# A change to a kernel

A Trainium2 kernel in raw Bass. Each change is traced through the code before it is run; then its result is given, and at the end why.

## The inputs

From the reference program:

~~~python
D_MODEL = 1024
BATCH = 1
SEQ = 512
DEPTH = 1
CHUNK = 64
N_META = 16
N_PAD = CHUNK - N_META
EPS = 1e-6
SSD_EXPAND = 2
SSD_D_INNER = SSD_EXPAND * D_MODEL
SSD_HEAD_DIM = 64
SSD_N_HEADS = SSD_D_INNER // SSD_HEAD_DIM
SSD_N_GROUPS = 8
SSD_HEADS_PER_GROUP = SSD_N_HEADS // SSD_N_GROUPS
SSD_D_STATE = 128
SSD_CONV_W = 4
SSD_CONV_DIM = SSD_D_INNER + 2 * SSD_N_GROUPS * SSD_D_STATE
SC_WIDTH = D_MODEL
SC_CONV_W = 3
N_BRANCH = 2
PEER_HEADS = 8
PEER_N_KEYS = 128
PEER_N_EXPERTS = PEER_N_KEYS * PEER_N_KEYS
PEER_D_KEY = 256
PEER_HALF = PEER_D_KEY // 2
PEER_TOPK = 16
PEER_BLOCK = CHUNK
PROJ_SIZES = (
    SSD_D_INNER,
    SSD_D_INNER,
    SSD_N_GROUPS * SSD_D_STATE,
    SSD_N_GROUPS * SSD_D_STATE,
    SSD_N_HEADS,
    SC_WIDTH,
    SC_WIDTH,
    SC_WIDTH,
    N_BRANCH * D_MODEL,
)
PROJ_TOTAL = sum(PROJ_SIZES)
N_HEADS_A = 8
N_KV_A = 2
HEAD_DIM_A = 64
WINDOW = 128
BLOCK = 128
N_HEADS_B = 8
QK_NOPE = 64
QK_ROPE = 32
V_DIM_B = 64
Q_LORA = 256
def setup_inputs(seed=0):
    out = dict(first_inputs(seed))
    for name, value in second_inputs(seed + 1).items():
        if name != "x":
            out[name + "_2"] = value
    return out
def setup_inputs(seed=0):
    import zlib
    import numpy as np
    out = dict(_drawn_inputs(seed))
    spreads = {}
    factors = {'ssd_conv_b': 3.0,
     'ssd_d': 3.41,
     'q_a_norm_2': 8.0,
     'kv_a_norm_2': 5.047,
     'post_norm_mix_2': 10.119,
     'pre_norm_mlp_2': 36.752,
     'post_norm_mlp_2': 52.94,
     'sinks_2': 7.207}
    for name, (base, spread) in spreads.items():
        noise = np.random.default_rng([zlib.crc32(name.encode()), seed]).standard_normal(out[name].shape)
        drawn = base * np.exp(spread * noise) if base else spread * noise
        out[name] = __import__('jax').numpy.asarray(drawn.astype(out[name].dtype))
    for name, factor in factors.items():
        out[name] = (out[name] * factor).astype(out[name].dtype)
    return out
~~~

## The kernel

This version passes the check below. Parts that the changes do not touch are left out, as marked.

~~~python
from collections import namedtuple
from contextlib import ExitStack
import concourse.bass as bass
import numpy as np
from concourse import mybir
F32 = mybir.dt.float32
BF16 = mybir.dt.bfloat16
I32 = mybir.dt.int32
U32 = mybir.dt.uint32
ALU = mybir.AluOpType
ACT = mybir.ActivationFunctionType
AX = mybir.AxisListType.X
ds = bass.ds
P = 128
D = 1024
KD = D // P
S = 512
NT = S // P
TT = 2
TOK = TT * P
META = 16
# ... lines 22 to 28 stand in the diff
HEADS, HDIM, GROUPS, STATE = 32, 64, 8, 128
HPG = HEADS // GROUPS
GW = HPG * HDIM
# ... lines 32 to 40 left out
PH, NKEY, TOPK = 8, 128, 16
SLOTS = PH * TOPK
HA, KVA, DA = 8, 2, 64
# ... lines 44 to 50 left out
class Chain:
    def __init__(self, eng, sem):
        self.eng, self.sem, self.n = eng, sem, 0
# ... lines 54 to 58 left out
    def link(self, ins):
        self.mark(ins)
        self.wait()
# ... lines 62 to 65 left out
def _program(nc, t, out, top):
# ... lines 67 to 72 left out
    def sem(name, keep=False):
# ... lines 74 to 93 left out
    def sbuf(ctx, name, shape, dt=F32):
        return ctx.enter_context(nc.sbuf_tensor(unique(name), shape, dt))
    def psum(ctx, name, shape, dt=F32):
        return ctx.enter_context(nc.psum_tensor(unique(name), shape, dt))
# ... lines 98 to 105 left out
    ident = sbuf(top, "ident", [P, P])
# ... lines 107 to 112 left out
    with nc.Block() as block:
        @block.gpsimd
        def _(pool):
            pool.memset(ident[:], 0.0).then_inc(const_init, 1)
# ... lines 117 to 139 left out
    block = top.enter_context(nc.Block())
# ... lines 141 to 143 left out
    def norm_turn(tag, src, gain, dst, off, load=None, meta=None, row_gain_dram=None, keep=None, turn=True,
                  bg=None, ahead=(), constants=(), ready=None):
        n_tiles = src.shape[1]
        with ExitStack() as ctx:
# ... lines 148 to 153 left out
            scale = sbuf(ctx, tag + "scale", [P, n_tiles + 1])
# ... lines 155 to 212 left out
            def _(dve):
                enter(dve)
                chain = Chain(dve, step)
                for n, (x, y, i, rows) in enumerate(parts):
# ... lines 217 to 224 left out
                    else:
                        dve.tensor_scalar(y, x, scale[0:rows, i:i + 1], None, ALU.mult).then_inc(scaled, 1)
# ... lines 227 to 292 left out
    h = sbuf(top, "h", [P, NT, D])
    part_h = [h[:, i * TT:(i + 1) * TT, :] for i in range(2)]
# ... lines 295 to 301 stand in the diff
        uT = sbuf(first, "uT", [P, KD, L])
# ... lines 303 to 313 left out
        state = sbuf(first, "state", [P, INNER])
# ... lines 315 to 319 left out
        def block_one(half, buffers, lend, bg, plans):
            M = 0 if half else META
# ... lines 322 to 325 left out
            with ExitStack() as ctx:
                z = sbuf(ctx, "z", [P, TT, INNER])
                with ExitStack() as mixed:
                    xs = sbuf(mixed, "xs", [P, TT, INNER])
                    cf = sbuf(mixed, "cf", [P, GROUPS, M + TOK])
                    dt = sbuf(mixed, "dt", [P, TT + 1, HEADS])
# ... lines 332 to 338 stand in the diff
                            conv, carry, buffers, half, bg, (small_in, 16 * SMALL_LOADS))
                    end_stage()
                    plan()
                    scan(frame, (ident, identb, upper, ones, hidden, eps),
                         z, xs, xs_meta, bt, bt_meta, bf, cf, dt, state, small.head_rows, half, bg)
                    end_stage()
                with ExitStack() as mixed:
                    yT = sbuf(mixed, "yT", [P, INNER // P, TOK])
                    plan()
                    merge(frame, ident, uT, z, yT, tiles_of(z[:]), tiles_of(u1[:]), part_h[half], small, half, bg)
# ... lines 349 to 355 stand in the diff
                end_stage()
                plan()
                route(frame, slab_loader, ident, xT, slab, chosen[half], weight[half],
                      state, small.count, bg, [f[2] for f in first], chosen_ready)
                end_stage()
        free = h[:].rearrange("p m d -> p (m d)")
# ... lines 362 to 368 stand in the diff
        block_one(1, [uT[:, i, 0:META + TOK - SC_TAPS + 1] for i in range(7)],
                  (part_h[1], tiles_of(u1[:])), bg, PLAN_ONE + (UNITS,))
# ... lines 371 to 374 left out
    def block_two(half, seen, now, plans):
# ... lines 376 to 384 left out
        with ExitStack() as ctx:
# ... lines 386 to 389 left out
            with ExitStack() as heads:
                qaT = sbuf(heads, "qaT", [P, WA // P, TOK])
                with ExitStack() as part:
                    xT = sbuf(part, "xT", [P, KD, TOK])
                    slab = [sbuf(part, f"in2_slab{i}", [P, KD, SLAB]) for i in range(2)]
# ... lines 395 to 417 left out
        with ExitStack() as ctx:
            y = sbuf(ctx, "mlp_y", [P, TT, D])
            xT = sbuf(ctx, "mlp_xT", [P, KD, TOK])
            slab = [sbuf(ctx, f"mlp_slab{i}", [P, KD, SLAB]) for i in range(2)]
# ... lines 422 to 436 left out
def project(frame, slab_loader, ident, uT, z, xs, xs_meta, bt, bt_meta, bf, cf, dt, constants, carry,
            buffers, half, bg, constants_in):
    nc, t, sem, sbuf, psum, block, enter, leave, leave_sync = frame
    M = 0 if half else META
    W = M + TOK
    A = META + TOK if half else 0
    CONV = 4 * KD
    w_in = t["w_in"][0]
    with ExitStack() as ctx:
        slab = [sbuf(ctx, f"in_slab{i}", [P, KD, SLAB]) for i in range(2)]
# ... lines 447 to 450 left out
        bank = [psum(ctx, f"product{i}", [P, 512]) for i in range(4)]
# ... lines 452 to 457 left out
        product, pre_ready = sem("product_done"), sem("conv_in_ready")
# ... lines 459 to 466 left out
        def _(sp):
            enter(sp)
            for s in range(2):
                sp.dma_start(slab[s][:], w3[:, :, O_XS + s * SLAB:O_XS + (s + 1) * SLAB]).then_inc(landed[s], 16)
# ... lines 471 to 475 left out
        def _(pe):
# ... lines 477 to 500 left out
            for m in range(TT + (M > 0)):
                rows = P if m < TT else META
                at = A + M + m * P if m < TT else 0
# ... lines 504 to 508 left out
            for s in range(INNER // SLAB):
                pe.wait_ge(landed[s % 2], 16 * (CONV // 8 + s // 2 + 1))
                for m in range(TT):
# ... lines 512 to 514 left out
                    at = A + M + m * P
# ... lines 516 to 523 left out
        def _(act):
# ... lines 525 to 534 left out
            def drain(n):
# ... lines 536 to 540 left out
                act.activation(dst[:, :, c:c + P], turned[n % 2][:, 0:TT, :], ACT.Copy).then_inc(turn_used, 1)
            for n in range(CONV + 3):
                if n < CONV:
# ... lines 544 to 551 left out
                    act.activation(pre[n % 2][:, CONV_TAPS - 1:], bank[n % 4][:, 0:W], ACT.Copy).then_inc(pre_ready, 1)
# ... lines 553 to 559 left out
            for n in range(INNER // SLAB * TT):
                s, m = n // TT, n % TT
                act.wait_ge(product, CONV + 2 * (n + 1))
                act.activation(z[:, m, s * SLAB:(s + 1) * SLAB], bank[n % 4][:], ACT.Silu).then_inc(z_used, 1)
# ... lines 564 to 567 left out
        def _(dve):
# ... lines 569 to 571 left out
                for b in pre:
                    dve.memset(b[:, 0:CONV_TAPS - 1], 0.0).then_inc(cleared, 1)
# ... lines 574 to 580 stand in the diff
                    ins = dve.scalar_tensor_tensor(a, b[:, k:k + W], taps[:, n, k:k + 1], a, ALU.mult, ALU.add)
                    if k < CONV_TAPS - 1:
# ... lines 583 to 592 left out
def scan(frame, consts, z, xs, xs_meta, bt, bt_meta, bf, cf, dt, state, rows, half, bg):
    nc, t, sem, sbuf, psum, block, enter, leave, leave_sync = frame
    ident, identb, upper, ones, hidden, eps = consts
    M = 0 if half else META
    C = TT + (M > 0)
    N = GROUPS * TT
    SETS = 1 + (M > 0)
    QUAD = 4
    QW = QUAD * GW
    FIRST = GROUPS if M else 0
    with ExitStack() as ctx:
# ... lines 604 to 613 left out
        xend = sbuf(ctx, "xend", [P, 2, QW])
        decay = [sbuf(ctx, f"decay{i}", [P, HPG, P]) for i in range(2)]
        mixer = [sbuf(ctx, f"mixer{i}", [P, HPG, P]) for i in range(2)]
        y = sbuf(ctx, "y", [P, GW])
        square = sbuf(ctx, "y_square", [P, GW])
# ... lines 619 to 629 stand in the diff
            sem(x) for x in ("dt_ready", "adt_ready", "sums_done", "left_ready", "exps_ready"))
        staged, seg_done, decay_done, mixer_ready, off_done, yo_done, state_done, y_ready = (
            sem(x) for x in ("staged", "seg_done", "decay_done", "mixer_ready", "off_done", "yo_done",
                             "state_done", "y_ready"))
# ... lines 634 to 647 left out
        def _(act):
            enter(act)
            for n, (x, y_) in enumerate(each(soft[1], soft[2])):
                act.wait_ge(abs_ready, n + 1)
                act.activation(y_, x, ACT.Exp, scale=-1.0).then_inc(exp_ready, 1)
# ... lines 653 to 670 left out
            for q in range(N + 2):
                if q < N:
                    c, g = q // GROUPS, q % GROUPS
                    act.wait_ge(seg_done, q + 1)
                    if q >= 2:
                        act.wait_ge(mixer_ready, q - 1)
                    for h in range(HPG):
                        ins = act.activation(decay[q % 2][:, h, :], seg[q % 2][:, h, :], ACT.Exp,
                                             bias=nacum[:, c, g * HPG + h:g * HPG + h + 1])
# ... lines 680 to 687 stand in the diff
        @block.vector
        def _(dve):
# ... lines 690 to 722 left out
            if M:
                dve.tensor_copy(totals[0:META, TT], v[0:META, TT]).then_inc(totals_ready, 1)
# ... lines 725 to 729 left out
            if M:
                x = heads(xs_meta[:, :], HDIM)
                chain.link(dve.tensor_tensor(x, x, per_head(soft[0][0:META, TT, :], HDIM), ALU.mult))
                dve.tensor_tensor(x, x, per_head(to_end[0:META, TT, :], HDIM), ALU.mult).then_inc(meta_ready, 1)
            def stage(quad):
# ... lines 735 to 738 left out
                d, e = heads(xdt[:, quad % 2, :], HDIM), heads(xend[:, quad % 2, :], HDIM)
                chain.link(dve.tensor_tensor(d, x, per_head(soft[0][:, c, h], HDIM), ALU.mult))
                chain.mark(dve.tensor_tensor(e, d, per_head(to_end[:, c, h], HDIM), ALU.mult))
                dve.tensor_tensor(x, x, per_head(rows[:, 2, h], HDIM), ALU.mult).then_inc(staged, 1)
# ... lines 743 to 749 stand in the diff
                dve.wait_ge(yo_done, q + 1)
                if q:
# ... lines 752 to 759 left out
            for q in range(N + 1):
                if q < N:
                    c, g = q // GROUPS, q % GROUPS
                    h, w = slice(g * HPG, (g + 1) * HPG), slice(g * GW, (g + 1) * GW)
                    dve.wait_ge(decay_done, q + 1)
# ... lines 765 to 783 stand in the diff
                dve.tensor_tensor(heads(z[:, c, :], GW), heads(z[:, c, :], GW),
                                  per_head(scale[:, c * GROUPS:(c + 1) * GROUPS], GW), ALU.mult)
# ... lines 786 to 789 left out
        def _(pe):
# ... lines 791 to 798 left out
            def begin(q):
# ... lines 800 to 808 stand in the diff
                    a = adt[:, c, g * HPG + h:g * HPG + h + 1].to_broadcast([P, P])
                    ins = pe.matmul(seg[q % 2][:, h, :], a, upper[:], start=False, stop=h == HPG - 1,
                                    skip_group_check=True)
                ins.then_inc(seg_done, 1)
# ... lines 813 to 815 left out
                pe.wait_ge(meta_ready, 1)
# ... lines 817 to 823 stand in the diff
            def inside(q):
                pe.wait_ge(mixer_ready, q + 1)
                for h in range(HPG):
                    ins = pe.matmul(yo[q % 2][:, 0, h * HDIM:(h + 1) * HDIM], mixer[q % 2][:, h, :],
# ... lines 828 to 855 stand in the diff
        self.landed = [sem(f"rows_landed{i}", keep=True) for i in range(self.RING)]
# ... lines 857 to 865 stand in the diff
        return half, section % 2 == 0, section // 2, at
    def by_tensor(self, n):
        return sum(1 for x in self.tensor_units if x < n)
    def by_vector(self, n):
        return n - self.by_tensor(n)
    def row(self, n):
        return self.rows[:, n % self.RING, :]
    def start(self, half, u, h, chosen, weight, ready):
# ... lines 874 to 876 left out
        def _(pool):
            for n in range(half * UNITS, (half + 1) * UNITS):
                _, dot, m, at = self.place(n)
# ... lines 880 to 882 left out
                if before in self.tensor_units:
                    pool.wait_ge(self.pe_used, self.by_tensor(before + 1))
                elif before >= 0:
                    pool.wait_ge(self.rows_used, self.by_vector(before + 1))
                pool.indirect_dma_start(
                    out=self.row(n), out_offset=None, in_=self.tables[0 if dot else 1],
# ... lines 889 to 918 stand in the diff
            dots = half * UNITS + (2 * m + 1) * SLOTS
            if dots > self.goal:
                break
            act.wait_ge(self.rows_used, self.by_vector(dots))
            act.activation(self.coef[:, m, :], self.coef[:, m, :], ACT.Gelu).then_inc(self.gelu_ready, 1)
            self.active += 1
    def use(self, dve, n):
        for n in range(self.done, min(self.done + n, self.goal)):
            half, dot, m, at = self.place(n)
            u, h, weight = self.halves[half]
            if dot:
                self._dot(dve, n, u[:, m, :], self.coef[:, m, at:at + 1])
            else:
                if at == 0:
                    dve.wait_ge(self.gelu_ready, half * TT + m + 1)
                    dve.tensor_tensor(self.coef[:, m, :], self.coef[:, m, :], weight[:, m, :],
                                      ALU.mult).then_inc(self.coef_ready, 1)
                    dve.wait_ge(self.coef_ready, half * TT + m + 1)
                if n not in self.tensor_units:
                    turn = self.by_vector(n) - self.by_vector(n - at)
                    self._add(dve, n, turn, (u if turn % 2 else h)[:, m, :], self.coef[:, m, at:at + 1])
                if at == SLOTS - 1:
                    self._sum_up(dve, n + 1, u[:, m, :], h[:, m, :])
            self.done = n + 1
# ... lines 943 to 946 left out
    def _add(self, dve, n, turn, o, coef):
        dve.wait_ge(self.landed[n % self.RING], 16 * (n // self.RING + 1))
        dve.wait_ge(self.rows_used, self.by_vector(n) - 1)
        if turn == 1:
            dve.tensor_scalar(o, self.row(n), coef, None, ALU.mult).then_inc(self.rows_used, 1)
        else:
            dve.scalar_tensor_tensor(o, self.row(n), coef, o, ALU.mult, ALU.add).then_inc(self.rows_used, 1)
    def _sum_up(self, dve, end, u, h):
        shared = self.by_tensor(end) > self.by_tensor(end - SLOTS)
        dve.wait_ge(self.rows_used, self.by_vector(end))
# ... lines 957 to 963 stand in the diff
                ins = dve.tensor_tensor(o, o, self.total[side][:], ALU.add)
        ins.then_inc(self.complete, 1)
    def use_rest(self, dve):
        self.use(dve, self.goal - self.done)
def merge(frame, ident, uT, z, yT, gates, vT, h, small, half, bg):
    nc, t, sem, sbuf, psum, block, enter, leave, leave_sync = frame
# ... lines 970 to 975 left out
    with ExitStack() as ctx:
        slab = [sbuf(ctx, f"mix_slab{i}", [P, KD, SLAB]) for i in range(2)]
# ... lines 978 to 985 left out
        product = sem("mix_product_done")
# ... lines 987 to 1020 left out
        def _(pe):
# ... lines 1022 to 1040 left out
            def tiles(r, lhs, rhs, k_tiles, w, twice=False):
                if r >= 2:
                    wait_drained(pe, r - 2)
                for j in range(2):
                    for k in range(k_tiles):
                        ins = pe.matmul(pair[r % 2][:, j, 0:w], lhs(j, k), rhs(k), start=k == 0, stop=k == k_tiles - 1)
# ... lines 1047 to 1052 stand in the diff
                for q in range(2):
                    conv = (n - CONV) % 3 < 2
                    tiles(r, lambda j, k: slab[n % 2][:, k, (2 * q + j) * P:(2 * q + j + 1) * P],
# ... lines 1056 to 1080 left out
        def _(act):
            enter(act)
            act.sem_inc(gates_used, 4)
            for j in range(KI):
                act.wait_ge(turned_done, j + 1)
                act.activation(yT[:, j, :], turned[j % 4][:, 0, :], ACT.Copy,
                               scale=gain[:, j:j + 1]).then_inc(turned_used, 1)
# ... lines 1088 to 1092 left out
            for s in range(2):
                for q in range(2):
# ... lines 1095 to 1097 left out
                    act.activation(sc[:, 2 * q:2 * q + 2, :], pair[q % 2][:, :, 0:W], ACT.Copy).then_inc(sc_used, 1)
# ... lines 1099 to 1102 left out
        def _(dve):
# ... lines 1104 to 1152 left out
            for n in range(OUT, OUT + 2):
                for m in range(TT):
# ... lines 1155 to 1157 left out
                    if bg:
                        bg.use(dve, BG_MERGE[5])
# ... lines 1160 to 1166 stand in the diff
    w_q = t["peer_w_q"][0].rearrange("(k p) n -> p k n", p=P)
    Q = 2 * PH
    with ExitStack() as ctx:
# ... lines 1170 to 1173 left out
        rest = sbuf(ctx, "score_rest", [P, TT, NKEY])
        best_now = sbuf(ctx, "best_now", [P, TT, TOPK])
# ... lines 1176 to 1181 stand in the diff
        pairs = sbuf(ctx, "pairs", [P, PH, TOPK * TOPK])
        pairs_rest = sbuf(ctx, "pairs_rest", [P, PH, TOPK * TOPK])
# ... lines 1184 to 1198 stand in the diff
            enter(sp)
            sp.dma_start(keys[:], t["peer_sub_keys"][0].rearrange("h j k d -> k (h j) d")).then_inc(keys_in, 16)
            slab_loader(sp, slab, landed, scores_done, 4,
# ... lines 1202 to 1204 left out
        def _(pe):
# ... lines 1206 to 1222 left out
            for i in range(0, 2):
                for j in range(8):
# ... lines 1225 to 1228 left out
                    for k in range(KD):
                        ins = pe.matmul(product[j % 2][:, 0:TOK], slab[j // 4][:, k, c:c + P], uT[:, k, :],
                                        start=k == 0, stop=k == KD - 1)
# ... lines 1232 to 1240 stand in the diff
            enter(act)
            for b in range(Q // 4):
                act.wait_ge(turned_done, b + 1)
                act.activation(keysT[:, 4 * b:4 * b + 4, :], turned[b % 2][:], ACT.Copy).then_inc(turned_used, 1)
            act.sem_inc(q_used, 2)
            act.sem_inc(scores_used, 2)
            def drain_scores(i, j):
                act.wait_ge(scores_done, i * 8 + (j + 1))
                act.wait_ge(searched, i * 8 + (j + 1))
                act.activation(score[j % 2][:], scores[j % 2][:, 0:TT, :], ACT.Copy).then_inc(scores_used, 1)
            for i in range(0, 2):
                for j in range(8):
                    act.wait_ge(product_done, i * 8 + (j + 1))
                    act.wait_ge(scores_used, i * 8 + (j + 1))
# ... lines 1255 to 1268 stand in the diff
            enter(dve)
# ... lines 1270 to 1299 left out
            for m in range(TT):
                row = lambda x: x[:, ds(m, 1), :].rearrange("p a (h j n) -> p (a h) j n", j=2, n=TOPK)
# ... lines 1302 to 1310 left out
                dve.tensor_tensor(top_[:], top_[:], expsum[:].unsqueeze(2).to_broadcast([P, PH, TOPK]),
                                  ALU.subtract).then_inc(centred, 1)
                p = pos[:].rearrange("p h k -> p (h k)")
# ... lines 1314 to 1320 stand in the diff
                        hit, half_posf[:, half, :].unsqueeze(2).to_broadcast([P, SLOTS, TOPK]),
                        count[:].unsqueeze(1).to_broadcast([P, SLOTS, TOPK]), ALU.is_equal))
# ... lines 1323 to 1329 left out
                dve.scalar_tensor_tensor(
                    chosen[:, ds(m, 1), :].rearrange("p a n -> p (a n)"), key_no[:, 0, :], float(NKEY),
                    key_no[:, 1, :], ALU.mult, ALU.add).then_inc(chosen_ready, 1)
# ... lines 1333 to 1335 left out
                chain.link(dve.tensor_tensor(
                    weight[:, ds(m, 1), :].rearrange("p a (h k) -> p (a h) k", k=TOPK), top_[:],
                    expsum[:].unsqueeze(2).to_broadcast([P, PH, TOPK]), ALU.mult))
# ... lines 1339 to 1345 stand in the diff
LATENT = DA * KVA + Q_LORA + KV_LORA + ROPE
O2_QA = 2 * D
O2_KA = O2_QA + WA
O2_END = O2_KA + KVA * DA + LATENT
def project_two(frame, slab_loader, xT, slab, landed, gates, qaT, kaT, latent, twice, bg):
    nc, t, sem, sbuf, psum, block, enter, leave, leave_sync = frame
    w_in = t["w_in_2"][0].rearrange("(k p) n -> p k n", p=P)
    REST = O2_END - O2_KA
    with ExitStack() as ctx:
        rest = sbuf(ctx, "in2_rest", [P, KD, REST])
        twice_ready = sem("ka_twice_ready")
        bank = [psum(ctx, f"in2_product{i}", [P, 2, TOK]) for i in range(4)]
        narrow = psum(ctx, "kr_product", [P, TT, ROPE])
        rest_in, product, drained, narrow_done = (
            sem(x) for x in ("in2_rest_in", "in2_product_done", "in2_drained", "kr_done"))
        GATES, QA, KA = 8, 10, 11
        @block.sync
        def _(sp):
# ... lines 1364 to 1368 left out
            sp.dma_start(slab[0][:], w_in[:, :, O2_QA:O2_QA + SLAB]).then_inc(landed[0], 16)
# ... lines 1370 to 1408 left out
        def _(act):
            enter(act)
            act.sem_inc(drained, 4)
            for i in range(0, 2):
# ... lines 1413 to 1415 left out
                if i == 0:
                    act.wait_ge(rest_in, 16)
                    for j in range(KVA):
                        act.activation(twice[:, :, j, :].rearrange("p k (a d) -> p k a d", a=2),
                                       rest[:, :, j * DA:(j + 1) * DA].unsqueeze(2).to_broadcast([P, KD, 2, DA]),
                                       ACT.Copy).then_inc(twice_ready, 1)
            n = GATES
            for dst in [qaT[:, 0:2, :], qaT[:, 2:4, :], kaT[:]]:
                act.wait_ge(product, n + 1)
                act.activation(dst, bank[n % 4][:], ACT.Copy).then_inc(drained, 1)
# ... lines 1426 to 1442 left out
def latent_heads(frame, ident, eps, small, constants_in, latent, qbT, kbT, values, half, bg):
    nc, t, sem, sbuf, psum, block, enter, leave, leave_sync = frame
# ... lines 1445 to 1452 left out
    with ExitStack() as ctx:
# ... lines 1454 to 1459 left out
        scale = sbuf(ctx, "latent_scale", [P, TT, 2])
# ... lines 1461 to 1470 left out
        bank = [psum(ctx, f"lat_bank{i}", [P, 512]) for i in range(4)]
# ... lines 1472 to 1475 left out
        product, q_ready, kv_ready, step = (sem(x) for x in ("lat_product", "q_tm_ready", "kv_tm_ready", "rope_step"))
# ... lines 1477 to 1486 left out
        def _(act):
# ... lines 1488 to 1495 left out
            act.activation(root[:, :, 0], ss[:, :, 0], ACT.Sqrt, scale=1.0 / Q_LORA, bias=eps[:]).then_inc(rooted, 1)
            act.activation(root[:, :, 1], ss[:, :, 1], ACT.Sqrt, scale=1.0 / KV_LORA, bias=eps[:]).then_inc(rooted, 1)
            act.wait_ge(*constants_in)
            for j in range(3):
                act.wait_ge(turned_done, j + 1)
                act.activation(latT[:, j, :], lturn[j][:, 0:TT, :].rearrange("p m c -> p (m c)"), ACT.Copy,
                               scale=gain[:, j:j + 1]).then_inc(latT_ready, 1)
            act.wait_ge(reduced, 1)
            act.activation(wave[:], wave[:], ACT.Sin).then_inc(waved, 1)
            for m in range(TT):
                for side in range(2):
                    act.wait_ge(product, 4 * m + 2 + side + 1)
                    b = bank[2 + side][:].rearrange("p (h d) -> p h d", d=KVB)
                    act.activation(k_tm[:, m, 4 * side:4 * side + 4, 0:NOPE], b[:, :, 0:NOPE], ACT.Copy)
                    act.activation(values[:, m, 4 * side:4 * side + 4, :], b[:, :, NOPE:], ACT.Copy).then_inc(kv_ready, 1)
            for n in range(0, 2 * HB, 2):
                act.wait_ge(head_turned, n + 1)
                act.activation(qbT[0:QB, n // 2, :], bank[n % 4][0:QB, 0:TOK], ACT.Copy).then_inc(head_used[0], 1)
# ... lines 1514 to 1517 left out
        def _(dve):
# ... lines 1519 to 1522 left out
            for m in range(TT):
                dve.tensor_scalar(normed[:, m, 0:2, :], latent[:, m, CQ:CKV].rearrange("p (a b) -> p a b", b=P),
                                  scale[:, m, 0:1], None, ALU.mult).then_inc(scaled, 1)
# ... lines 1526 to 1562 left out
            dve.tensor_copy(k_tm[:, :, :, NOPE:], krot[:].unsqueeze(2).to_broadcast([P, TT, HB, ROPE])).then_inc(kv_dve, 1)
            if bg:
                bg.use(dve, 3)
            for m in range(TT):
                for side in range(2):
                    dve.wait_ge(product, 4 * m + side + 1)
                    dve.tensor_copy(q_tm[:, m, 4 * side:4 * side + 4, :],
                                    bank[side][:, 0:HB * QB // 2].rearrange("p (h d) -> p h d", d=QB)).then_inc(q_ready, 1)
# ... lines 1571 to 1587 left out
        def _(pe):
# ... lines 1589 to 1596 left out
            for m in range(TT):
                for side in range(2):
                    if m:
                        pe.wait_ge(q_ready, 2 * (m - 1) + side + 1)
# ... lines 1601 to 1605 left out
                for side in range(2):
                    if m:
                        pe.wait_ge(kv_ready, 2 * (m - 1) + side + 1)
                    pe.matmul(bank[2 + side][:], latT[:, 2, m * P:(m + 1) * P],
                              wkv[:, side * 512:(side + 1) * 512], start=True, stop=True).then_inc(product, 1)
# ... lines 1611 to 1622 left out
def attend(frame, consts, small, qaT, qbT, seen, outA, outB, half, bg):
    nc, t, sem, sbuf, psum, block, enter, leave, leave_sync = frame
    ident, identb, hidden = consts
    SA, SB = DA ** -0.5, QB ** -0.5
    units = [("A", m, h) for m in range(TT) for h in range(HA)] + [("B", m, h) for m in range(TT) for h in range(HB)]
    N = len(units)
# ... lines 1629 to 1632 left out
    with ExitStack() as ctx:
# ... lines 1634 to 1636 left out
        row = sbuf(ctx, "pos_row", [P, S])
# ... lines 1638 to 1645 left out
        total = sbuf(ctx, "att_sum", [P, N])
# ... lines 1647 to 1660 left out
        def _(pe):
            enter(pe)
            def scores(u):
# ... lines 1664 to 1668 left out
                side = slice(h % 2 * DA, h % 2 * DA + DA)
# ... lines 1670 to 1694 left out
            def weigh(u):
# ... lines 1696 to 1700 left out
                side = slice(h % 2 * 64, h % 2 * 64 + 64)
# ... lines 1702 to 1716 left out
        def _(act):
            enter(act)
            def exps(u):
# ... lines 1720 to 1724 left out
                if kind == "A":
                    n += 1
                    src, scale = e[u % 2][:, 0:n], SA
                else:
                    src, scale = s_bank[u % 2][:, 0:n], SB
                act.activation(p_[u % 4][:, 0:n], src, ACT.Exp, bias=nb[:, u:u + 1], scale=scale,
                               accum_out=total[:, u:u + 1]).then_inc(exp_done, 1)
            def drain(u):
# ... lines 1733 to 1736 left out
                act.activation(pT[u % 2][:, 0:n], t_bank[u % 2][:, 0:n], ACT.Copy).then_inc(pt_ready, 1)
# ... lines 1738 to 1746 left out
        def _(dve):
# ... lines 1748 to 1754 left out
            for m in range(TT):
                for k in range(2):
                    at = max(half * TT + m - 1 + k, 0)
# ... lines 1758 to 1786 left out
            def out(u):
                kind, m, h = units[u]
                dve.wait_ge(pv_done, u + 1)
                side = slice(h % 2 * 64, h % 2 * 64 + 64)
                o = outA if kind == "A" else outB
                dve.tensor_copy(o[side, h // 2, m * P:(m + 1) * P], o_bank[u % 2][side, 0:P]).then_inc(out_done, 1)
# ... lines 1793 to 1804 left out
def merge_two(frame, outA, outB, gates, mixed, bg):
    nc, t, sem, sbuf, psum, block, enter, leave, leave_sync = frame
    KW = WA // P
    with ExitStack() as ctx:
        slab = [sbuf(ctx, f"out2_slab{i}", [P, KD * SLAB]) for i in range(3)]
        bank = [psum(ctx, f"out2_product{i}", [P, 2, TOK]) for i in range(4)]
        landed = [sem(f"out2_landed{i}") for i in range(4)]
        product, used, drained = sem("out2_product_done"), sem("gated_b"), sem("out2_drained")
        w_out = t["w_out_2"][0].rearrange("(k p) n -> p k n", p=P)
        @block.sync
        def _(sp):
# ... lines 1816 to 1819 left out
            for i in range(2):
                if i:
                    sp.wait_ge(product, KD // 2)
                sp.dma_start(slab[(2 + i) % 3][:].rearrange("p (k n) -> p k n", k=KD),
                             w_out[:, :, i * SLAB:(i + 1) * SLAB]).then_inc(landed[2 + i], 16)
# ... lines 1825 to 1872 left out
        def _(act):
            enter(act)
            for n in range(KD, KD + 2 * TT):
                act.wait_ge(product, n + 1)
                i, m = (n - KD) // TT, n % TT
                act.activation(mixed[:, m, i * SLAB:(i + 1) * SLAB], bank[n % 4][:].rearrange("p a b -> p (a b)"),
                               ACT.Copy).then_inc(drained, 1)
# ... lines 1880 to 1882 left out
def norm_add(frame, tag, src, gain_dram, h, eps, bg, out=None, ready=None):
    nc, t, sem, sbuf, psum, block, enter, leave, leave_sync = frame
    with ExitStack() as ctx:
# ... lines 1886 to 1888 left out
        ss, root, scale = (sbuf(ctx, tag + x, [P, TT]) for x in ("ss", "root", "scale"))
# ... lines 1890 to 1906 left out
        def _(act):
            enter(act)
            for m in range(TT):
                act.activation(square[:], src[:, m, :], ACT.Square, accum_out=ss[:, m:m + 1]).then_inc(squared, 1)
                act.wait_ge(squared, m + 1)
                act.activation(root[:, m:m + 1], ss[:, m:m + 1], ACT.Sqrt, scale=1.0 / D, bias=eps[:]).then_inc(rooted, 1)
# ... lines 1913 to 1933 left out
def mlp(frame, slab_loader, xT, slab, landed, y, bg):
    nc, t, sem, sbuf, psum, block, enter, leave, leave_sync = frame
# ... lines 1936 to 1941 left out
    with ExitStack() as ctx:
        upT = sbuf(ctx, "upT", [P, KF, TOK])
        bank = [psum(ctx, f"mlp_up{i}", [P, 2, TOK]) for i in range(4)]
# ... lines 1945 to 1950 left out
        def _(sp):
            enter(sp)
            slab_loader(sp, up_slab, landed, up_done, 2, [(lambda s: w_up[:, :, ds(s * SLAB, SLAB)], FF // SLAB)])
            for s in range(KF // PER):
                if s < 2:
                    sp.wait_ge(up_done, 2 * (FF // SLAB + s - 1))
# ... lines 1957 to 2027 left out
~~~

## The check

Each version is built for the chip and then run in the instruction-level simulator with its race detector on. The run must end, and the outputs must be finite and agree with the reference within bounds. A version can fail by a data race, a semaphore race, a deadlock, NaN or inf, wrong values, a read of memory that it has not written, or a refusal by the build. The simulator fills memory that was never written with NaN and refuses most reads of bytes that still belong to an earlier tile.

## Change 1, to the kernel above

~~~diff
--- before.py
+++ after.py
@@ -22,7 +22,7 @@
 L = META + S
 EPS = 1e-6
 SLAB = 512
-PLAN_ONE = (140, 60, 172, 12)
+PLAN_ONE = (128, 128, 128, 8)
 PLAN_TWO = (10, 14, 86, 44, 108, 64, 12, 16)
 NEG = -1.0e30
 INNER = 2048
@@ -295,7 +295,7 @@
     u1 = sbuf(top, "u", [P, TT, D])
     chosen1, weight1 = sbuf(top, "chosen", [P, TT, SLOTS], I32), sbuf(top, "weight", [P, TT, SLOTS])
     experts = ExitStack()
-    bg = Experts(nc, t, sem, experts, block)
+    bg = Experts(nc, t, sem, experts, block, ident)
     chosen_ready = sem("chosen_ready", keep=True)
     first = ExitStack()
     with first:
@@ -332,7 +332,7 @@
                     xs_meta = bt_meta = None
                     if M:
                         xs_meta = lend[2][0:META, :]
-                        bt_meta = sbuf(mixed, "bt_meta", [META, GROUPS * STATE])
+                        bt_meta = lend[3][0:META, :]
                     bt, bf = lend[0:2]
                     plan()
                     project(frame, slab_loader, ident, uT, z, xs, xs_meta, bt, bt_meta, bf, cf, dt,
@@ -349,7 +349,7 @@
                     end_stage()
             with ExitStack() as ctx:
                 xT = uT[:, :, 0:TOK] if half else sbuf(ctx, "ffn_uT", [P, KD, TOK])
-                slab = lend[3:5] or [sbuf(ctx, f"q_slab{i}", [P, KD, SLAB])[:] for i in range(2)]
+                slab = lend[4:6] or [sbuf(ctx, f"q_slab{i}", [P, KD, SLAB])[:] for i in range(2)]
                 plan()
                 first = first_slabs("q", slab, t["peer_w_q"][0], 0)
                 norm_turn("ffn_", part_h[half], None, xT, 0, row_gain_dram=t["ln_ffn"], keep=u[half], bg=bg, ahead=first)
@@ -362,7 +362,7 @@
         ring = bg.rows[:].rearrange("p r d -> p (r d)")
         spare = [ring[:, 0:2 * D].rearrange("p (m n) -> p m n", m=TT),
                  ring[:, 2 * D:2 * D + GROUPS * (META + TOK)].rearrange("p (g n) -> p g n", g=GROUPS),
-                 ring[:, 5 * D:7 * D]] + [
+                 ring[:, 5 * D:7 * D], ring[:, 7 * D:8 * D]] + [
                      ring[:, 8 * i * D // 2:8 * (i + 1) * D // 2].rearrange("p (k n) -> p k n", k=KD) for i in range(2)]
         block_one(0, [free[:, i * 512:(i + 1) * 512] for i in range(7)], spare, None, ())
         bg.start(0, u[0], part_h[0], chosen[0], weight[0], chosen_ready)
@@ -574,7 +574,7 @@
             dve.wait_ge(*constants_in)
             for n in range(CONV):
                 if bg:
-                    bg.use(dve, 3)
+                    bg.use(dve, 4)
                 dve.wait_ge(tap_ready, n + 1)
                 a, b = acc[n % 2], pre[n % 2]
                 for k in range(1, CONV_TAPS):
@@ -619,11 +619,17 @@
         ssq = sbuf(ctx, "y_ssq", [P, N])
         root = sbuf(ctx, "y_root", [P, N])
         scale = sbuf(ctx, "y_scale", [P, N])
+        if bg:
+            bg.share_with_tensor(ctx, psum)
         sums = psum(ctx, "sums", [P, 512])
         seg = [psum(ctx, f"seg{i}", [P, HPG, P]) for i in range(2)]
-        cb = [psum(ctx, f"cb{i}", [P, 512]) for i in range(2)]
         yo = [psum(ctx, f"yo{i}", [P, 2, GW]) for i in range(2)]
-        grown = [sums, psum(ctx, "grown", [P, 512])]
+        if bg:
+            both = psum(ctx, "cb", [P, 512])
+            cb, grown = [both[:, i * P:(i + 1) * P] for i in range(2)], [sums[:, i * GW:(i + 1) * GW] for i in range(2)]
+        else:
+            cb = [psum(ctx, f"cb{i}", [P, 512])[:, 0:P] for i in range(2)]
+            grown = [x[:, 0:GW] for x in (sums, psum(ctx, "grown", [P, 512]))]
         abs_ready, exp_ready, one_ready, log_ready, a_exp = (
             sem(x) for x in ("abs_ready", "exp_ready", "one_ready", "log_ready", "a_exp"))
         dt_ready, adt_ready, sums_done, left_ready, exps_ready = (
@@ -680,8 +686,12 @@
                     ins.then_inc(decay_done, 1)
                 if q >= 2:
                     square_group(q - 2)
+                if bg:
+                    bg.diagonals(act, SETS_S + SETS_Q * q)
             act.wait_ge(squared, N)
             act.activation(root[:], ssq[:], ACT.Sqrt, scale=1.0 / GW, bias=eps[:]).then_inc(root_ready, 1)
+            if bg:
+                bg.diagonals(act, UNITS)
             leave(act)
             if bg:
                 bg.activate(act)
@@ -743,7 +753,7 @@
             stage(0)
             for g in range(FIRST):
                 dve.wait_ge(off_done, g + 1)
-                dve.tensor_copy(state[:, g * GW:(g + 1) * GW], grown[g % 2][:, 0:GW]).then_inc(state_done, 1)
+                dve.tensor_copy(state[:, g * GW:(g + 1) * GW], grown[g % 2]).then_inc(state_done, 1)
             ychain = Chain(dve, y_step)
             def finish_group(q):
                 c, g = q // GROUPS, q % GROUPS
@@ -765,19 +775,19 @@
                     if q >= 2:
                         dve.wait_ge(yo_done, q - 1)
                     dve.tensor_tensor(mixer[q % 2][:], decay[q % 2][:],
-                                      cb[q % 2][:, 0:P].unsqueeze(1).to_broadcast([P, HPG, P]),
+                                      cb[q % 2].unsqueeze(1).to_broadcast([P, HPG, P]),
                                       ALU.mult).then_inc(mixer_ready, 1)
                     dve.wait_ge(off_done, FIRST + q + 1)
                     ychain.link(dve.tensor_tensor(heads(state[:, w], HDIM), heads(state[:, w], HDIM),
                                                   per_head(whole[:, c, h], HDIM), ALU.mult))
-                    dve.tensor_tensor(state[:, w], state[:, w], grown[q % 2][:, 0:GW],
+                    dve.tensor_tensor(state[:, w], state[:, w], grown[q % 2],
                                       ALU.add).then_inc(state_done, 1)
                 if q:
                     finish_group(q - 1)
                 if q % QUAD == 1 and q // QUAD + 1 < N // QUAD:
                     stage(q // QUAD + 1)
                 if bg:
-                    bg.use(dve, 3)
+                    bg.use(dve, SETS_Q)
             dve.wait_ge(root_ready, 1)
             chain.link(dve.reciprocal(scale[:], root[:]))
             for c in range(TT):
@@ -800,9 +810,9 @@
                 c, g = q // GROUPS, q % GROUPS
                 if q >= 2:
                     pe.wait_ge(decay_done, q - 1)
-                    pe.wait_ge(mixer_ready, q - 1)
+                    pe.wait_ge(mixer_ready, q if bg else q - 1)
                 at = slice(M + c * P, M + (c + 1) * P)
-                pe.matmul(cb[q % 2][:, 0:P], bf[:, g, at], cf[:, g, at], start=True, stop=True)
+                pe.matmul(cb[q % 2], bf[:, g, at], cf[:, g, at], start=True, stop=True)
                 pe.matmul(seg[q % 2][:], identb[:], hidden[:].unsqueeze(1).to_broadcast([P, HPG, P]),
                           start=True, stop=False, skip_group_check=True)
                 for h in range(HPG):
@@ -817,7 +827,7 @@
             for g in range(FIRST):
                 if g >= 2:
                     pe.wait_ge(state_done, g - 1)
-                pe.matmul(grown[g % 2][:, 0:GW], bt_meta[:, g * STATE:(g + 1) * STATE],
+                pe.matmul(grown[g % 2], bt_meta[:, g * STATE:(g + 1) * STATE],
                           xs_meta[:, g * GW:(g + 1) * GW], start=True, stop=True).then_inc(off_done, 1)
             def product(x, q):
                 return x[:, q // QUAD % 2, q % QUAD * GW:(q % QUAD + 1) * GW]
@@ -828,28 +838,36 @@
                                     product(xdt, q)[:, h * HDIM:(h + 1) * HDIM], start=True, stop=True)
                 ins.then_inc(yo_done, 1)
             for q in range(N + 1):
-                if q + 1 < N:
+                if q + 1 < N and not bg:
                     begin(q + 1)
                 if q < N:
                     c, g = q // GROUPS, q % GROUPS
                     pe.wait_ge(staged, q // QUAD + 1)
                     if q >= 2:
                         pe.wait_ge(y_ready, q - 1)
-                    if FIRST + max(q - 1, 0):
-                        pe.wait_ge(state_done, FIRST + max(q - 1, 0))
+                    done = q if bg else FIRST + max(q - 1, 0)
+                    if done:
+                        pe.wait_ge(state_done, done)
                     pe.matmul(yo[q % 2][:, 1, :], cf[:, g, M + c * P:M + (c + 1) * P], state[:, g * GW:(g + 1) * GW],
                               start=True, stop=True)
-                    pe.matmul(grown[q % 2][:, 0:GW], bt[:, c, g * STATE:(g + 1) * STATE], product(xend, q),
+                    pe.matmul(grown[q % 2], bt[:, c, g * STATE:(g + 1) * STATE], product(xend, q),
                               start=True, stop=True).then_inc(off_done, 1)
+                if q + 1 < N and bg:
+                    begin(q + 1)
                 if q:
                     inside(q - 1)
+                if bg:
+                    bg.tensor_sums(pe, SETS_S + SETS_Q * q)
+            if bg:
+                bg.tensor_sums(pe, UNITS)
             leave(pe)
 UNITS = 2 * TT * SLOTS
 class Experts:
     RING = 16
-    SHARE = 64
-    def __init__(self, nc, t, sem, ctx, block):
-        self.block = block
+    DIAGS = 6
+    IN_SCAN, IN_SEARCH, IN_PAIRS, SEARCH = (1, 3, 6), (1, 3, 6), (1, 2, 4, 5, 6, 7), 72
+    def __init__(self, nc, t, sem, ctx, block, ident):
+        self.block, self.ident = block, ident
         self.tables = t["peer_u"][0], t["peer_v"][0]
         self.rows = ctx.enter_context(nc.sbuf_tensor("expert_rows", [P, self.RING, D], F32, side="right"))
         self.coef = ctx.enter_context(nc.sbuf_tensor("expert_coef", [P, TT, SLOTS], F32, side="right"))
@@ -857,9 +875,12 @@
         self.rows_used, self.gelu_ready, self.coef_ready, self.summed, self.complete, self.pe_used, self.diag_ready = (
             sem(x, keep=True) for x in ("rows_used", "gelu_ready", "coef_ready", "experts_summed", "experts_complete",
                                         "rows_used_by_pe", "diagonal_ready"))
-        self.tensor_units = [n for n in range(UNITS - self.SHARE, UNITS) if n % 2]
+        self.diag = ctx.enter_context(nc.sbuf_tensor("expert_diag", [P, self.DIAGS, P], F32, side="right"))
+        self.tensor_units = [n for n in range(SLOTS, 2 * SLOTS) if n % 8 in self.IN_SCAN]
+        self.tensor_units += [n for n in range(3 * SLOTS, 3 * SLOTS + self.SEARCH) if n % 8 in self.IN_SEARCH]
+        self.tensor_units += [n for n in range(3 * SLOTS + self.SEARCH, 4 * SLOTS) if n % 8 in self.IN_PAIRS]
         self.halves = []
-        self.goal = self.done = self.active = self.diags = self.products = 0
+        self.goal = self.done = self.active = self.diags = self.products = self.sums = self.base = 0
     def place(self, n):
         half, r = divmod(n, UNITS)
         section, at = divmod(r, SLOTS)
@@ -889,30 +910,32 @@
                     in_offset=bass.IndirectOffsetOnAxis(ap=picks[:, m * SLOTS + at:m * SLOTS + at + 1], axis=0)
                     ).then_inc(self.landed[n % self.RING], 16)
     def plan(self, n):
-        self.goal = min(self.goal + n, UNITS * len(self.halves))
-    def share_with_tensor(self, ctx, psum, ident, room):
-        self.ident = ident
-        self.diag = [room[:, i * P:(i + 1) * P] for i in range(4)]
-        self.total = [psum(ctx, f"odd_sum{i}", [P, 512]) for i in range(2)]
+        self.base, self.goal = self.goal, min(self.goal + n, UNITS * len(self.halves))
+    def share_with_tensor(self, ctx, psum):
+        self.total = [psum(ctx, f"expert_sum{i}", [P, 512]) for i in range(2)]
     def diagonals(self, act, n):
-        for k in range(self.diags, self.diags + n):
+        end = self.by_tensor(min(self.base + n, self.goal))
+        for k in range(self.diags, end):
             half, _, m, at = self.place(self.tensor_units[k])
             act.wait_ge(self.coef_ready, half * TT + m + 1)
-            if k >= 4:
-                act.wait_ge(self.pe_used, k - 3)
-            act.activation(self.diag[k % 4], self.ident[:], ACT.Copy, scale=self.coef[:, m, at:at + 1]
+            if k >= self.DIAGS:
+                act.wait_ge(self.pe_used, k - self.DIAGS + 1)
+            act.activation(self.diag[:, k % self.DIAGS, :], self.ident[:], ACT.Copy, scale=self.coef[:, m, at:at + 1]
                            ).then_inc(self.diag_ready, 1)
-        self.diags += n
-    def odd_sums(self, pe, n):
-        for k in range(self.products, self.products + n):
+        self.diags = max(self.diags, end)
+    def tensor_sums(self, pe, n):
+        end = self.by_tensor(min(self.base + n, self.goal))
+        for k in range(self.products, end):
             unit = self.tensor_units[k]
+            tile = unit // SLOTS * SLOTS
             pe.wait_ge(self.landed[unit % self.RING], 16 * (unit // self.RING + 1))
             pe.wait_ge(self.diag_ready, k + 1)
             for side in range(2):
-                ins = pe.matmul(self.total[side][:], self.diag[k % 4], self.row(unit)[:, side * 512:(side + 1) * 512],
-                                start=k == 0, stop=k == len(self.tensor_units) - 1)
+                ins = pe.matmul(self.total[side][:], self.diag[:, k % self.DIAGS, :],
+                                self.row(unit)[:, side * 512:(side + 1) * 512],
+                                start=k == self.by_tensor(tile), stop=k == self.by_tensor(tile + SLOTS) - 1)
             ins.then_inc(self.pe_used, 1)
-        self.products += n
+        self.products = max(self.products, end)
     def activate(self, act):
         while self.active < TT * len(self.halves):
             half, m = divmod(self.active, TT)
@@ -957,7 +980,8 @@
         ins = dve.tensor_tensor(h, h, u, ALU.add)
         if shared:
             ins.then_inc(self.summed, 1)
-            dve.wait_ge(self.summed, 1)
+            self.sums += 1
+            dve.wait_ge(self.summed, self.sums)
             dve.wait_ge(self.pe_used, self.by_tensor(end))
             for side in range(2):
                 o = h[:, side * 512:(side + 1) * 512]
@@ -1047,6 +1071,8 @@
                     if twice and j == 0:
                         ins.then_inc(product, 1)
                 ins.then_inc(product, 1)
+            if bg:
+                pe.wait_ge(bg.complete, 1)
             r = 0
             for n in range(CONV, SSD):
                 pe.wait_ge(landed[n % 2], 16 * (n // 2 + 1))
@@ -1160,7 +1186,7 @@
             leave(dve)
             if bg:
                 bg.use_rest(dve)
-BG_MERGE = (50, 8, 8, 10, 6, 5)
+BG_MERGE = (36, 6, 6, 8, 4, 4)
 def route(frame, slab_loader, ident, uT, slab, chosen, weight, room, count, bg,
           landed, chosen_ready):
     nc, t, sem, sbuf, psum, block, enter, leave, leave_sync = frame
@@ -1176,6 +1202,8 @@
         at_now = sbuf(ctx, "at_now", [P, TT, TOPK], U32)
         best = sbuf(ctx, "best", [P, TT, Q * TOPK])
         at = sbuf(ctx, "best_at", [P, TT, Q * TOPK])
+        if bg:
+            bg.share_with_tensor(ctx, psum)
         product = [psum(ctx, f"q_product{i}", [P, 512]) for i in range(2)]
         scores = [psum(ctx, f"scores{i}", [P, NT, NKEY]) for i in range(2)]
         turned = [psum(ctx, f"keys_turned{i}", [P, 4, P]) for i in range(2)]
@@ -1184,15 +1212,13 @@
         top_ = sbuf(ctx, "pairs_top", [P, PH, TOPK])
         pos = sbuf(ctx, "pairs_pos", [P, PH, TOPK], U32)
         half_pos = sbuf(ctx, "half_pos", [P, 2, SLOTS], U32)
-        half_posf = sbuf(ctx, "half_posf", [P, 2, SLOTS])
-        key_no = sbuf(ctx, "key_no", [P, 2, SLOTS])
+        half_posf, key_no = [room[:, i * TOK:(i + 1) * TOK].rearrange("p (k n) -> p k n", n=SLOTS) if bg
+                             else sbuf(ctx, x, [P, 2, SLOTS])[:] for i, x in enumerate(("half_posf", "key_no"))]
         expsum = sbuf(ctx, "route_expsum", [P, PH])
         keys_in = sem("keys_in")
         product_done, turned_done, turned_used = sem("q_product_done"), sem("keys_turned_done"), sem("keys_turned_used")
         q_used, scores_done, scores_used, searched = (
             sem(x) for x in ("q_used", "scores_done", "scores_used", "searched"))
-        if bg:
-            bg.share_with_tensor(ctx, psum, ident, room)
         step, centred, exped = sem("route_step"), sem("route_centred"), sem("route_exped")
         @block.sync
         def _(sp):
@@ -1232,9 +1258,11 @@
                     ins.then_inc(product_done, 1)
                     if j:
                         score_tile(i, j - 1)
+                    if bg:
+                        bg.tensor_sums(pe, SETS_J * (8 * i + j))
                 score_tile(i, 7)
             if bg:
-                bg.odd_sums(pe, bg.SHARE // 2)
+                bg.tensor_sums(pe, UNITS)
             leave(pe)
         @block.scalar
         def _(act):
@@ -1255,14 +1283,16 @@
                     act.activation(qT[j % 2], product[j % 2][:, 0:TOK], ACT.Copy).then_inc(q_used, 1)
                     if j:
                         drain_scores(i, j - 1)
+                    if bg:
+                        bg.diagonals(act, SETS_J * (8 * i + j))
                 drain_scores(i, 7)
             for m in range(TT):
                 if bg:
-                    bg.diagonals(act, (SETS_M[0] + SETS_M[1]) // 2 if m == 0 else sum(SETS_M) // 2)
+                    bg.diagonals(act, 16 * SETS_J + m * sum(SETS_M) + SETS_M[0] + SETS_M[1])
                 act.wait_ge(centred, m + 1)
                 act.activation(top_[:], top_[:], ACT.Exp).then_inc(exped, 1)
             if bg:
-                bg.diagonals(act, bg.SHARE // 2 - bg.diags)
+                bg.diagonals(act, UNITS)
             leave(act)
         @block.vector
         def _(dve):
@@ -1314,7 +1344,7 @@
                 chain.mark(dve.tensor_scalar(half_pos[:, 0, :], p, 4, None, ALU.logical_shift_right))
                 chain.mark(dve.tensor_scalar(half_pos[:, 1, :], p, 15, None, ALU.bitwise_and))
                 chain.wait()
-                chain.link(dve.tensor_copy(half_posf[:], half_pos[:]))
+                chain.link(dve.tensor_copy(half_posf, half_pos[:]))
                 for half in range(2):
                     hit = pairs[:].rearrange("p h (k n) -> p (h k) n", n=TOPK)
                     chain.link(dve.tensor_tensor(
@@ -1339,7 +1369,7 @@
             leave(dve)
             if bg:
                 bg.use_rest(dve)
-SETS_J, SETS_M = 4, (8, 8, 8, 8)
+SETS_S, SETS_Q, SETS_J, SETS_M = 5, 8, 4, (8, 8, 6, 6)
 QB, KVB = NOPE + ROPE, NOPE + VB
 Q_LORA, KV_LORA = 256, 128
 WA = HA * DA
~~~

### Trace

1. The diff in order.
   - PLAN_ONE becomes 128, 128, 128, 8.
   - `Experts` takes `ident`.
   - `bt_meta` moves to ring columns 7D to 8D. The q slabs move to `lend[4:6]`.
   - Project uses 4 units per trip.
   - Scan gains two `expert_sum` banks. With `bg`, `cb` becomes two 128-column parts of one bank, and `grown` two 256-column parts of `sums`.
   - ACT and PE in scan gain `diagonals` and `tensor_sums`.
   - DVE operands follow the new slices, with SETS_Q = 8.
   - The PE waits in `begin` and before `grown` change, and `begin(q + 1)` moves after the `grown` product.
   - `Experts` gets a 6-deep `diag`, new `tensor_units`, `base` and `sums`.
   - Merge's PE waits on `complete`.
   - Route puts `half_posf` and `key_no` into `room` and interleaves the sums.

2. Plan: which units run where? UNITS = 2·2·128 = 512. The goals are 128, 256, 384, 392, 512. Dots of m=0 run in project, adds of m=0 in scan, dots of m=1 in merge, 8 adds in the ffn norm, and the rest in route. `activate` tests `dots > self.goal`. In project 128 > 128 is false, so the Gelu is issued there. For m=1 the value is 384 against merge's goal 384. Merge's tail on ACT is left out, so whether it is issued there or in the norm is not visible.

3. `bt_meta`: is [16, 1024] clear of its neighbours? `spare[1]` covers 2048 to 2048+8·272 = 4224, `spare[2]` 5120 to 7168, and `spare[3]` 7168 to 8192. The q slabs cover 0 to 8192, but they are filled after scan's `end_stage()`. `bg.start` follows `block_one(0)`. For half 1, `lend` has two entries, so `lend[4:6]` is empty and the `or` allocates. This closes.

4. PSUM space. Scan with `bg`: 2 expert sums, 1 `sums`, 2 `seg`, 2 `yo`, 1 `cb` = 8 banks. Route: 2 + 2 + 2 + 2 = 8. Both fit. `expert_diag` adds 6·128·4 = 3072 bytes per partition. The SBUF total cannot be formed from the printed lines.

5. Sums by TensorE. Units 128 to 255 with n%8 in (1,3,6) give 48. k = 0 starts and k = 47 stops, from `by_tensor(tile)` and `by_tensor(tile + SLOTS)`. Units 385, 387 and 390 fall in the norm, where no PE call exists. Route's first call covers them, since its loop runs from `self.products` to `end`. The gather of 401 blocks until then, while rows through 400 suffice for goal 392. DVE skips tensor units, and `turn` counts vector units only: n=128 gives turn 0 into h, n=130 turn 1 starts u. No value fault follows.

6. Can the ring of 16 deadlock in scan? The DVE uses before the loop are left out; with SETS_S = 5 there, DVE in trip q reaches offset 8q+12. Its gather needs offset 8q-4 released. PE in trip q-1 covers offsets below 5+8(q-1) = 8q-3, so exactly enough. PE trip q-1 needs mixers through q-1 for `begin(q)`, which precede DVE's trip q. The diagonals of ACT trip q-1 need `pe_used` from PE trip q-2, with about 3 new per trip against a depth of 6.

7. Last trips. DVE trip 15 reaches unit 255 and waits for `pe_used` 48. Offset 126 is done in PE trip 16, after `inside(15)`, which needs `mixer_ready` 16, already given by DVE in trip 15. Its diagonal comes from ACT trip 16 after `square_group(14)`, whose y comes from `finish_group(14)`, before DVE's `bg.use` of trip 15. No cycle.

8. Route: after 16 trips of 4, offset 64 is unit 456 = 384+72, matching SEARCH. ACT then issues diagonals to 64+16 = 80 and later to 64+28+16 = 108. The gather of unit 499 needs vector units through 483, which m=0's 28 uses give. This closes if the left-out uses follow SETS_M. `half_posf` takes 256 columns of `room` and is written by `tensor_copy` before the `is_equal` read.

9. Merge: `complete` ≥ 1 is raised by the last `ins` of `_sum_up` for m=0. The PE wait precedes the `tiles` products, so old expert-sum banks are not rewritten there early. The allocation of the transposes is left out.

10. `grown` in one bank: does PE write one half while DVE reads the other? With `bg`, `done = q`. At q=1, `state_done` 1 means DVE has finished reading half 0. At q=15 it waits for 15. At q=0 there is no earlier group, because FIRST = 0. This closes by `pe.wait_ge(state_done, done)`.

11. `cb` in one bank: same question. `begin` says `if q >= 2:` and inside it `pe.wait_ge(mixer_ready, q if bg else q - 1)`. For `begin(2)` the wait is 2, so the reads of groups 0 and 1 are over. At `begin(15)` it is 15, which also closes.

12. `begin(1)` runs in PE trip 0, and the guard `q >= 2` skips both waits. PE passes `staged` ≥ 1, finds `done` = 0, issues the `yo` and `grown[0]` products, then `pe.matmul(cb[q % 2], ...)` writes columns 128 to 255 of `both`. DVE trip 0 waits only on `decay_done` 1 and reads `cb[0]`, columns 0 to 127 of the same bank on all quadrants, for `mixer[0]`.

13. Is there another order between the two? `staged` 1 is raised by `stage(0)`, before DVE's `mixer[0]`, so it frees PE before the read. `decay_done` 1 comes from `seg_done` 1 of `begin(0)`, and nothing in it depends on `begin(1)`. `mixer_ready` 1 is first awaited by `inside(0)`, in PE trip 1. So write and read are unordered. Before the change `cb0` and `cb1` were separate banks, and the skip at q=1 was sound. The Trainium skill's PSUM page states that a TensorE write and a VectorE read of one bank and quadrant at once are an error even on disjoint columns.

14. Weighing: the only fault found is the missing wait at group 1 in half 1's scan, ahead of everything in route. Deadlock and values closed on the printed lines. The remaining doubt is whether the two accesses are reported when their columns differ and their times may miss each other. The forecast is a PSUM bank conflict between PE's `cb[1]` write and DVE's `cb[0]` read.

Verdict before the run: it fails with a data race (chance of passing: 33 in 100).

### Result

The version failed with a data race.

~~~text
PsumBankConflict: PSUM bank conflict (core 0): PE WRITE(cb_308) and the earlier DVE READ(cb_308) both use PSUM bank 7, partitions 0-31, and nothing orders them: the earlier instruction is DVE instruction #890 and engine PE is only synchronized with DVE instructions through #889.
Prior Instruction I-7759 : DVE TensorTensor wait:S[decay_done_321]>=1 out=[dt.float32@mixer0_294_set:[[512, 128], [1, 512]]] in=[dt.float32@decay0_292_set:[[512, 128], [1, 512]], dt.float32@cb_308_set:[[512, 128], [0, 4], [1, 128]]] op=AluOpType.mult  update:S[mixer_ready_322]++1
Current Instruction I-8286 :  PE Matmult out=[dt.float32@cb_308_set+128:[[512, 128], [1, 128]]] in=[dt.float32@cf_253_set+256:[[2048, 128], [1, 128]], dt.float32@u_25_set+256:[[2048, 128], [1, 128]]] start_tensor_calc=True stop_tensor_calc=True tile_size=(128, 128) tile_position=(0, 0) 
~~~

## Trying a fix

Step 12 found it: PE's I-8286 writes `cb_308_set+128` from `cf_253_set+256`, which is group 1. DVE's I-7759 (#890) reads `cb_308_set` for `mixer0`; PE is synchronized only through #889. `begin(1)` must wait for `mixer_ready` 1 under `bg`.

~~~diff
--- before.py
+++ after.py
@@ -811,4 +811,5 @@
                 if q >= 2:
                     pe.wait_ge(decay_done, q - 1)
+                if q >= (1 if bg else 2):
                     pe.wait_ge(mixer_ready, q if bg else q - 1)
                 at = slice(M + c * P, M + (c + 1) * P)
~~~

Every `begin(q)` with `bg` and q above 0 now waits for `mixer_ready` q, so all earlier reads of the shared `cb` bank are over. The first mixer needs only `decay_done` 1, which follows from `begin(0)`, so the new wait closes no cycle. `grown` is already ordered by `done = q`. What remains is a second fault hidden behind the first, in merge's left-out bank layout, route's ring schedule or the SBUF total; a pass is likelier than not. Chance of passing: 77 in 100.

The patched version passed the check.

The run confirms that waiting for `mixer_ready` 1 in `begin(1)` ends the race and closes no cycle; the patched version was not run on a chip. It cures the fault. It gives up the overlap of `begin(1)` with the first mixer, `seg[1]` included, though that has its own bank. The forecast's "follows from `begin(0)`" leans on a left-out call, and its first mixer also comes after `stage(0)` in DVE's order.

## Why change 1 failed

The deciding rule is in the message and in the Trainium skill's PSUM page: two engines in one bank and quadrant must be ordered, disjoint columns included. Before the change the two `cb` tensors had separate banks, and `begin(1)` touched a bank that no earlier group had read. By that page an overlap on a chip raises `PSUM_COLLISION` and mostly corrupts the read; this kernel was not run there.

The trace in hindsight. The forecast was right, and for the real cause. Steps 12 and 13 decided it, and their conclusion holds. Two details are off, and neither changes a conclusion. In step 13, `inside(0)` is not the first wait that covers `mixer[0]`: earlier in PE trip 1 come `pe.wait_ge(state_done, done)` with 1 and `begin(2)` with `mixer_ready` 2, but both still follow `begin(1)`. Step 6 is one trip too strict: with three tensor units per trip and six diagonals, ACT trip q-1 needs `pe_used` only from PE trip q-3. The result settles step 14's doubt: the checker does report disjoint columns of one bank. The patched version passes, which settles for the simulator the deadlock and value questions of steps 5 to 8 and the space of step 4. Steps 2, 6, 7, 8 and 9 leaned on left-out lines, and step 13's account of `begin(0)` on a call that is not printed.

To carry over. When double buffers that had a PSUM bank each are packed into one, recheck the second buffer's first write: a reuse wait guarded by `q >= 2` suits separate banks, while two parts of one bank on the same quadrants need the write of group q and the other engine's reads of group q-1 ordered, from `q == 1` on, by this wait or by another.
